# A change to a kernel

A Trainium2 kernel in raw Bass. Each change is traced through the code before it is run; then its result is given, and at the end why.

## The inputs

From the reference program:

~~~python
D_MODEL = 2048
BATCH = 1
SEQ = 256
DEPTH = 1
HEAD_DIM = 128
MIX_WIDTH = D_MODEL
A_HEADS = MIX_WIDTH // (2 * HEAD_DIM)
B_HEADS = MIX_WIDTH // (2 * HEAD_DIM)
A_WIDTH = A_HEADS * HEAD_DIM
B_WIDTH = B_HEADS * HEAD_DIM
DIFF_DIM = HEAD_DIM // 2
IN_WIDTH = 3 * A_WIDTH + 3 * B_WIDTH
DILATED_CONFIGS = ((128, 1), (512, 4), (2048, 16))
ROPE_THETA = 500000.0
ROPE_FRACTION = 4
D_FF = ((-(-8 * D_MODEL // 3) + 255) // 256) * 256
Q_BLOCK = 128
RMS_EPS = 1e-6
SUBLN_EPS = 1e-5
NEG_INF = -1e30
RET_HEADS = 4
RET_HEAD_DIM = 256
RET_WIDTH = RET_HEADS * RET_HEAD_DIM
RET_CHUNK = 128
RET_ROPE_THETA = 10000.0
MOBA_HEADS = 8
MOBA_HEAD_DIM = 128
MOBA_WIDTH = MOBA_HEADS * MOBA_HEAD_DIM
MOBA_BLOCK = 256
MOBA_TOPK = 3
MOBA_Q_CHUNK = 64
ROT_DIM = MOBA_HEAD_DIM // 4
D_FF_2 = 5632
CONV_WIDTH = 3
EPS = 1e-6
IN_SIZES = (RET_WIDTH, RET_WIDTH, RET_WIDTH, RET_WIDTH,
            MOBA_WIDTH, MOBA_WIDTH, MOBA_WIDTH,
            D_MODEL, D_MODEL)
def setup_inputs(seed=0):
    out = dict(first_inputs(seed))
    for name, value in second_inputs(seed + 1).items():
        if name != "x":
            out[name + "_2"] = value
    return out
def setup_inputs(seed=0):
    import zlib
    import numpy as np
    out = dict(_drawn_inputs(seed))
    spreads = {}
    factors = {'lambda_qk': 8.0,
     'subln': 3.861,
     'norm_ffn': 3.301,
     'ret_norm_w_2': 3.313,
     'conv_b_2': 8.0}
    for name, (base, spread) in spreads.items():
        noise = np.random.default_rng([zlib.crc32(name.encode()), seed]).standard_normal(out[name].shape)
        drawn = base * np.exp(spread * noise) if base else spread * noise
        out[name] = __import__('jax').numpy.asarray(drawn.astype(out[name].dtype))
    for name, factor in factors.items():
        out[name] = (out[name] * factor).astype(out[name].dtype)
    return out
~~~

## The kernel

This version passes the check below. Parts that the changes do not touch are left out, as marked.

~~~python
from collections import namedtuple
from contextlib import ExitStack
import numpy as np
import concourse.bass as bass
from concourse import mybir
from concourse.alu_op_type import AluOpType as ALU
F32 = mybir.dt.float32
F32R = mybir.dt.float32r
ACT = mybir.ActivationFunctionType
AX_X = mybir.AxisListType.X
P = 128
S = 256
TOK = S // P
D = 2048
KD = D // P
N = 512
C = 4
Q = D // N
FF = 5632
NF = FF // N
HD = 128
RD = 256
RING = 4
LEAD = RING - 1
# ... lines 25 to 45 left out
S_FORMS = {"P5": 0, "P6": 1, "P7": 2, "P3": 3}
RAW_SLOTS = 6
# ... lines 48 to 104 left out
UNITS = {("round", r): Unit(2, 3, 2) if KIND[r] == "R" else Unit(0, 1, 1) for r in UNIT_ROUNDS}
UNITS.update({("merge", n): Unit(0, 1, 2) for n in UNIT_MERGES})
def complete(order):
    parts = {"zeta": ("P3", "E73", "U2", "U3", "P6", "E46"), "epsilon": ("P5", "E5", "U2", "U3", "P7", "E73"),
# ... lines 109 to 134 left out
def attention_steps():
# ... lines 136 to 141 left out
    steps = {0: early(1, 7),
             1: [DOWN_T[0] + k for k in range(4)] + [STEP[("round", 2), f"v{k}"] for k in range(3)],
             2: early(3, 9),
             3: [ROUND_T[3] + 10 + k for k in range(9)],
             6: early(7, 7),
             7: [MERGE_T[0] + k for k in range(7)]}
    steps[4] = [ROUND_T[5] + 1 + k for k in range(6)]
    steps[5] = [STEP[("round", 5), name] for name in ("U3", "G3", "P4")] + early(6, 3)
    return {(r, t): s for r, ts in steps.items() for s, t in enumerate(ts)}
# ... lines 151 to 157 stand in the diff
G_ATTN1, G_FFN1, G_ATTN2, G_FFN2, G_FINAL, G_RET, G_SUBLN = 0, 16, 32, 48, 64, 80, 88
N_GAINS = 89
def keys_of(kind, qt):
    return (qt + 1) * P if kind == "M" else S
Load = namedtuple("Load", "weight row col slot release")
Step = namedtuple("Step", "slot count")
Sum = namedtuple("Sum", "count slot other other_count made name after")
def plan_weights():
    loads, steps, sums, more_free = [], [], {}, {}
    free = [-1] * RAW_SLOTS
    count = [0] * RAW_SLOTS
    def load(weight, row, col, release, slots=RING):
# ... lines 170 to 176 stand in the diff
    def project(weight, cols):
        for col in cols:
            for j in range(Q):
                tile(weight, j * N, col)
    def down(weight, row):
        for n in range(Q):
            tile(weight, row, n * N)
    def with_products(order, a_weight, a_col, b_weight, b_col, down_weight=None, down_row=0, slots=RING):
        b = len(steps)
        at = {name: b + k for k, name in enumerate(order)}
# ... lines 187 to 243 left out
        for weight in ("w_ret_up_2", "w_moba_up_2"):
# ... lines 245 to 251 left out
    count = 0
# ... lines 253 to 256 left out
def plan_pairs():
    count = [0, 0]
# ... lines 259 to 306 left out
        else:
            alternate([("merge", n, j) for j in range(4)], first)
        if n:
            alternate([("merge_down", n - 1, m) for m in range(Q)], 1 - last)
    alternate([("merge_down", Q - 1, m) for m in range(Q)], 1 - last)
    ffn(2, 1 - last)
    return pairs
def turn_bank(i, which, half):
    return 0 if i == NF - 1 and (which, half) == ("a", 1) else 3
def plan_misc_banks():
    used = [0] * 4
    before = {}
    def piece(key, banks):
        before[key] = {b: used[b] for b in banks}
        for b in banks:
            used[b] += 1
    def xt(phase, q):
        piece(("xt", phase, q), (0, 1) if q % 2 == 0 else (2, 3))
    def attention(r, s):
        if KIND[r] == "R":
            if 0 <= s < 2:
                piece(("scores", r, s), (s,))
            if 1 <= s < 3:
                piece(("values", r, s - 1), (s + 1,))
            if s == 5:
                piece(("out", r), (2, 3))
            return
        if 2 <= s < 6:
            piece(("probs", r, s - 2), (2,))
        if 0 <= s < 4:
            piece(("scores", r, s), (0, 1) if KIND[r] == "B" else (0,))
        if 3 <= s < 7:
            piece(("values", r, s - 3), (3,))
        if KIND[r] == "B" and s == 8:
            piece(("out", r), (2, 3))
    def steps(t0, t1):
# ... lines 343 to 349 left out
                    piece(("turn", r, turn_steps(r).index(t)), (0, 1))
# ... lines 351 to 378 left out
def build(nc, ins, out):
# ... lines 380 to 385 left out
    w_hi = place("w_hi", [P, RING, C, N], F32R, base + 32 * KB)
    w_lo = place("w_lo", [P, RING, C, N], F32R, base + 64 * KB)
    x = place("x", [P, TOK, D], F32, base + 96 * KB)
    xt_hi = place("xt_hi", [P, KD, S], F32R, base + 112 * KB)
    xt_lo = place("xt_lo", [P, KD, S], F32R, base + 128 * KB)
# ... lines 391 to 460 left out
    at = ph + 75 * KB
# ... lines 462 to 467 left out
    ident = small("ident", P)
    gains = small("gains", N_GAINS)
# ... lines 470 to 490 left out
    acc = ctx.enter_context(nc.psum_tensor("acc", [P, 2, TOK, N], F32))
    misc = ctx.enter_context(nc.psum_tensor("misc", [P, 4, N], F32))
    def sem(name):
        return ctx.enter_context(nc.semaphore(name))
    raw_ready = [sem(f"raw_ready{i}") for i in range(RAW_SLOTS)]
    hi_ready = sem("hi_ready")
    lo_ready = sem("lo_ready")
    first_hi_ready = sem("first_hi_ready")
    first_lo_ready = sem("first_lo_ready")
    tile_used = sem("tile_used")
# ... lines 501 to 506 stand in the diff
    tables_loaded = sem("tables_loaded")
    lam_loaded = sem("lam_loaded")
    tables2_loaded = sem("tables2_loaded")
    row_loaded = sem("final_row_loaded")
    stored = sem("stored")
# ... lines 512 to 516 left out
    xt_turned = sem("xt_turned")
    xt_hi_done = sem("xt_hi_done")
# ... lines 519 to 571 left out
    before = plan_misc_banks()
    loads, steps, sums, more_free = plan_weights()
    pairs = plan_pairs()
    def raw_tile(slot):
        return raw[:, slot] if slot < RING else raw_more[:, slot - RING]
    def pair_of(key):
        return pairs[key][0]
    def group_read(eng, key):
        pair, count = pairs[key]
        eng.wait_ge(pair_read[pair], count + 1)
    def bank_read(eng, key, b):
        eng.wait_ge(drained[b], before[key][b] + 1)
# ... lines 584 to 606 left out
    def tile_of(w, row, col):
        return w[bass.ds(row, C * P), bass.ds(col, N)].rearrange("(c p) n -> p c n", p=P)
    def part(r):
        return r % 2
    orr = out.rearrange("b (a p) d -> a p (b d)", p=P)
    block = ctx.enter_context(nc.Block())
# ... lines 613 to 623 stand in the diff
                sp.wait_ge(lo_ready, ld.release + 1)
            sp.dma_start(raw_tile(ld.slot), tile_of(ins[ld.weight][0], ld.row, ld.col)).then_inc(
                raw_ready[ld.slot], 16)
        for tok in range(TOK):
            for q in (2, 3):
                cols = slice(q * N, (q + 1) * N)
                sp.wait_ge(out_dve_ready, 2 * tok + q - 1)
                sp.dma_start(orr[tok][:, cols], x[:, tok, cols]).then_inc(stored, 16)
        sp.wait_ge(stored, 16 * Q * TOK)
    @block.gpsimd
# ... lines 634 to 639 stand in the diff
        pool.wait_ge(tile_used, 1)
        load(mask_a[:], ins["mask_a"], tables_loaded)
        load(mult_a[:], ins["mult_a"], tables_loaded)
        load(taps[:], ins["taps"], tables_loaded)
        pool.wait_ge(tile_used, FFN1_T + 1)
        load(final_row[:], ins["norm_final"].partition_broadcast(P), row_loaded)
# ... lines 646 to 650 left out
        pool.wait_ge(lo_ready, more_free[1] + 1)
        load(decay[:], ins["decay"], tables2_loaded)
        load(rope_r[:], ins["rope_r"], tables2_loaded)
        load(causal[:], ins["causal"], tables2_loaded)
        for i in range(1, NF):
            if i == NF - 1:
                pool.wait_ge(tile_used, STEP[("ffn2", i), "P4"] + 1)
                load(final_row[:], ins["final_norm_w_2"].partition_broadcast(P), row_loaded)
            for n in range(Q):
                group_read(pool, ("ffn2_down", i - 1, n))
                k = n % 2
                pool.dma_start(x[:, :, n * N:(n + 1) * N], staged[k][:], accum_op=ALU.add).then_inc(staged_added[k], 16)
    @block.tensor
    def _(pe):
# ... lines 665 to 670 stand in the diff
                    between()
                for j in range(C):
                    if t < FIRST:
                        pe.wait_ge(first_lo_ready, C * t + j + 1)
                    nc.tensor.matmul(bank, hi[:, j, :], w_hi[:, t % RING, j, :], start=first and j == 0, stop=False,
                                     skip_group_check=shared)
                    nc.tensor.matmul(bank, hi[:, j, :], w_lo[:, t % RING, j, :], start=False, stop=False,
                                     skip_group_check=shared)
# ... lines 679 to 684 stand in the diff
                for j in range(2):
                    nc.tensor.matmul(bank, hi[:, j, :], w_hi[:, t % RING, j0 + j, :], start=new and j == 0, stop=False,
                                     skip_group_check=True)
                    nc.tensor.matmul(bank, hi[:, j, :], w_lo[:, t % RING, j0 + j, :], start=False, stop=False,
                                     skip_group_check=True)
                    end = nc.tensor.matmul(bank, lo[:, j, :], w_hi[:, t % RING, j0 + j, :], start=False, stop=True,
                                           skip_group_check=True)
            end.then_inc(tile_used, 1)
        def both(banks, a_hi, a_lo):
            return [(bank, a_hi[:, :, tok * P:(tok + 1) * P], a_lo[:, :, tok * P:(tok + 1) * P])
                    for tok, bank in enumerate(banks)]
        def pair_banks(pair):
            return [acc[:, pair, tok, :] for tok in range(TOK)]
        def pair_free(key):
            pair, count = pairs[key]
            if count:
                pe.wait_ge(pair_read[pair], count)
        def bank_free(b, use):
            if isinstance(use, int) and use == 0:
                return
            pe.wait_ge(drained[b], use)
        def banks_free(key):
            for b, use in before[key].items():
                bank_free(b, use)
        def turn(src, banks):
            for j in range(C):
                for tok in range(TOK):
                    end = nc.tensor.transpose(
                        misc[:, banks[j // 2], (j % 2) * S + tok * P:(j % 2) * S + (tok + 1) * P],
                        src[:, tok, j * P:(j + 1) * P], ident[:, :])
            return end
        def turn_half(src, half, bank):
            for j in (2 * half, 2 * half + 1):
                for tok in range(TOK):
                    end = nc.tensor.transpose(misc[:, bank, j % 2 * S + tok * P:j % 2 * S + (tok + 1) * P],
                                              src[:, tok, j * P:(j + 1) * P], ident[:, :])
            return end
        def xt_piece(phase, q):
            if phase == 0:
                pe.wait_ge(x_loaded[q], 16)
            else:
                x_quarter(pe, {1: 1, 2: 2, 3: 4}[phase], q)
            banks_free(("xt", phase, q))
            banks = (0, 1) if q % 2 == 0 else (2, 3)
            turn(x[:, :, q * N:(q + 1) * N], banks).then_inc(xt_turned, 1)
        def xt_ready(phase, q):
            for b, use in before[("xt", phase, q)].items():
                pe.wait_ge(drained[b], use + 1)
        def attention(t):
            for r in range(8):
                s = attention_part(r, t)
                q_t, k_t, v, probs, p_t = (qt1, kt1, v1, probs1, pt1) if r < 4 else (qt2, kt2, v2, probs2, pt2)
                if KIND[r] == "R":
                    if 0 <= s < 2:
                        h = s
                        if h == 0:
                            for j in range(2):
                                for b in (0, 1):
                                    pe.wait_ge(drained[b], before[("turn", r, j)][b] + 1)
# ... lines 744 to 751 left out
                    if 1 <= s < 3:
# ... lines 753 to 755 left out
                        pe.wait_ge(drained[h], before[("scores", r, h)][h] + 1)
# ... lines 757 to 762 left out
                    if s == 5:
                        pe.wait_ge(y_normed, r - 1)
                        banks_free(("out", r))
                        turn(ret_o, (2, 3)).then_inc(y_turned, 1)
                    continue
                if 2 <= s < 6:
# ... lines 769 to 771 left out
                    src = probs[:, h % 2, 0] if r < 4 else probs[:, h % 2]
                    for kt in range(TOK):
                        for qt in range(TOK):
                            if kt * P >= keys_of(KIND[r], qt):
                                continue
                            at = kt * S + (qt - kt if KIND[r] == "M" else qt) * P
# ... lines 778 to 780 left out
                if 0 <= s < 4:
                    h = s
                    if h == 0:
                        for j in range(2):
                            for b in (0, 1):
                                pe.wait_ge(drained[b], before[("turn", r, j)][b] + 1)
# ... lines 787 to 801 left out
                if 3 <= s < 7:
# ... lines 803 to 805 left out
                    pe.wait_ge(drained[2], before[("probs", r, h)][2] + 1)
# ... lines 807 to 824 left out
                if KIND[r] == "B" and s == 8:
                    pe.wait_ge(y_normed, r - 1)
                    banks_free(("out", r))
                    turn(ybuf, (2, 3)).then_inc(y_turned, 1)
        def stage_turn(t):
            for r in range(8):
                if t in turn_steps(r):
# ... lines 832 to 835 left out
                    if j and ("round", r) in UNITS and KIND[r] != "R":
                        src = stage1_k if r < 4 else stage2_k
                    else:
                        src = stage1 if r < 4 else stage2
                    turn(src, (0, 1)).then_inc(stage_turned, 1)
        def small_pieces(t):
# ... lines 842 to 844 left out
                xt_piece(0, t + 2)
            for phase, t_last in ((1, DOWN_T[3]), (3, MERGE_T[Q])):
                if 1 <= t - t_last < 5:
                    xt_piece(phase, t - t_last - 1)
        def project(t0, key, phase=None, a=(xt_hi, xt_lo), tiles=Q, after=None, wait=None, between=None):
            pair_free(key)
# ... lines 851 to 857 stand in the diff
                         first=j == 0, last=j == tiles - 1, between=between if j == 0 else None)
                if after:
                    after(t0 + j)
        def down(t0, what, i, a_hi, a_lo, after=None):
            for n in range(Q):
                key = (what, i, n)
# ... lines 864 to 868 left out
        def pair_step(t, name, n, forms, s_hi, s_lo, banks, opened, free):
# ... lines 870 to 890 left out
            if name in WIDE_FORMS:
                parts = []
                for letter, form, j0 in WIDE_FORMS[name]:
                    new = start(letter)[0]
                    if isinstance(form, tuple):
                        cs, rows = slice(2 * C + 2 * form[1], 2 * C + 2 * form[1] + 2), (first, second)[form[0]]
                        hi, lo = xt_hi[:, cs, rows], xt_lo[:, cs, rows]
                    else:
                        pe.wait_ge(wide_lo_done, 1 if t < FFN2_T else 2)
                        hi, lo = wide_hi[:, form], wide_lo[:, form]
# ... lines 901 to 906 left out
            if name in S_FORMS:
                pe.wait_ge(s_lo_done, forms)
                hi, lo = s_hi[:, S_FORMS[name]], s_lo[:, S_FORMS[name]]
            else:
                cs = slice(0, C) if name == "P1" else slice(C, 2 * C)
                rows = second if name == "P4" else first
                hi, lo = xt_hi[:, cs, rows], xt_lo[:, cs, rows]
            products(t, [(banks[letter], hi, lo)], first=new, shared=True)
        def ffn_iteration(ffn, i, s_hi, s_lo, ready, after, within=None):
# ... lines 916 to 919 left out
            banks = {"alpha": alpha, "beta": beta, "gamma": gamma, "zeta": zeta, "epsilon": epsilon}
# ... lines 921 to 924 left out
            for k, name in enumerate(order_of(ffn, i)):
                t = STEP[stage, name]
                if name[0] == "D":
# ... lines 928 to 931 left out
                    products(t, both(pair_banks(pair_of(key)), *((ht_hi, ht_lo) if ffn == 1 else (h2_hi, h2_lo))),
                             between=within and within.get(name))
# ... lines 934 to 936 left out
        def pair_of_columns(stage, after):
            a_key, b_key = unit_keys(stage)
            bank = UNITS[stage].bank
            beta, gamma = pair_banks(pair_of(a_key))
            zeta, epsilon = pair_banks(pair_of(b_key))
            banks = {"alpha": misc[:, bank, :], "beta": beta, "gamma": gamma, "zeta": zeta, "epsilon": epsilon}
            free = {"alpha": lambda: banks_free(("unit", stage)), "beta": lambda: pair_free(a_key),
                    "zeta": lambda: pair_free(b_key), "epsilon": lambda: pair_free(b_key)}
            opened = set()
            for name in pair_order(stage):
                t = STEP[stage, name]
# ... lines 948 to 955 stand in the diff
                project(ROUND_T[r] + 4 * g, ("round", r, g), phase if g == 0 else None, after=small_pieces,
                        between=(lambda: xt_piece(0, 1)) if (r, g) == (0, 0) else None)
        def unit_round(r, after):
            if KIND[r] == "R":
                for g in range(2):
                    project(ROUND_T[r] + 4 * g, ("round", r, g), 2 if r == 4 and g == 0 else None, after=after)
# ... lines 962 to 965 left out
        def y_ready(i):
            if KIND[i] == "B":
                for b in (2, 3):
                    pe.wait_ge(drained[b], before[("out", i)][b] + 1)
            else:
                pe.wait_ge(drained[3], before[("values", i, 3)][3] + 1)
# ... lines 972 to 984 left out
        def hid_turn(i):
            pe.wait_ge(hid_ready, i + 1)
            banks_free(("ffn1", i))
            turn(hid, (0, 1)).then_inc(hid_turned, 1)
# ... lines 989 to 1021 left out
        def ret_ready():
            for r in (4, 5):
                for b in (2, 3):
                    pe.wait_ge(drained[b], before[("out", r)][b] + 1)
        def moba_ready():
            pe.wait_ge(drained[3], before[("values", 7, 3)][3] + 1)
# ... lines 1028 to 1038 left out
        def merged_turn(n):
            pe.wait_ge(merged_ready, n + 1)
            banks_free(("merge", n))
            turn(sig_moba, (0, 1)).then_inc(merged_turned, 1)
        def merge_down(t, n, after=None, a=(mg_hi, mg_lo)):
# ... lines 1044 to 1101 left out
        for tok in range(TOK):
# ... lines 1103 to 1116 left out
    def _(act):
# ... lines 1118 to 1133 left out
        def copy(dst, src, scale=1.0, func=ACT.Copy, **kw):
            return nc.scalar.activation(dst, src, func, scale=scale, **kw)
# ... lines 1136 to 1143 left out
        def xt_hi_piece(phase, q):
            act.wait_ge(xt_turned, 4 * phase + q + 1)
            gain = {0: gains[:, G_ATTN1:], 1: gains[:, G_FFN1:], 2: gain2[:, :], 3: gains[:, G_FFN2:]}[phase]
            banks = (0, 1) if q % 2 == 0 else (2, 3)
            for j in range(C):
                end = copy(xt_hi[:, C * q + j, :], misc[:, banks[j // 2], (j % 2) * S:(j % 2 + 1) * S],
                           gain[:, C * q + j:C * q + j + 1])
                if j % 2:
                    end.then_inc(xt_hi_done, 1)
# ... lines 1153 to 1162 left out
        def attention(t):
            for r in range(8):
# ... lines 1165 to 1168 left out
                if KIND[r] == "R":
                    if 1 <= s < 3:
                        h = s - 1
                        act.wait_ge(values_done, HEAD0[r] + h + 1)
                        for qt in range(TOK):
                            src = misc[:, 2 + h, qt * RD:(qt + 1) * RD]
# ... lines 1175 to 1217 left out
                if 0 <= s < 4:
# ... lines 1219 to 1221 left out
                    if KIND[r] == "B":
                        if h >= 2:
                            act.wait_ge(probs_turned, n - 1)
                        for c in range(2):
# ... lines 1226 to 1231 left out
                            end.then_inc(drained[c], 1)
# ... lines 1233 to 1239 left out
                if 3 <= s < 7:
                    h = s - 3
                    act.wait_ge(values_done, HEAD0[r] + h + 1)
                    if KIND[r] == "B":
                        copy(ybuf[:, :, h * HD:(h + 1) * HD],
                             misc[:, 3, 0:S].rearrange("p (a b) -> p a b", a=TOK)).then_inc(drained[3], 1)
                    else:
# ... lines 1247 to 1250 left out
                        copy(dst, misc[:, 3, 0:S]).then_inc(yhi_done, 1)
                if KIND[r] == "B" and s == 6:
                    act.wait_ge(drained[3], before[("values", r, 3)][3] + 1)
# ... lines 1254 to 1266 left out
        def pair_read_by_act(t, name, order, n, scale, banks, dst_a, dst_b, a_free, b_free):
            alpha, epsilon = banks
            if name == last_of(order, "P1", "E1"):
                act.wait_ge(tile_used, t + 1)
                a_free()
                copy(dst_a[:, 0, :], alpha, scale[:, 0:1]).then_inc(p1_copied, 1)
            if name == last_of(order, "P5", "E5"):
                act.wait_ge(tile_used, t + 1)
                b_free()
                copy(dst_b[:, 0, :], epsilon, scale[:, 0:1]).then_inc(p5_copied, 1)
            if name == last_of(order, "P7", "E73"):
                act.wait_ge(tile_used, t + 1)
                copy(dst_a[:, 1, :], alpha, scale[:, 1:2]).then_inc(p7_copied, 1)
# ... lines 1280 to 1306 left out
        def projections(t):
            for r in range(8):
                rs = rstd[:, 0, :] if r < 4 else rstd[:, 3, :]
                plain = r not in UNIT_ROUNDS
                for j in range(2):
# ... lines 1312 to 1315 left out
                    if t == turn_steps(r)[j]:
                        act.wait_ge(stage_turned, 2 * r + j + 1)
                        dst = (qt1, kt1)[j] if r < 4 else (qt2, kt2)[j]
                        copy(dst[:, 0:2, :], misc[:, 0, :].rearrange("p (a b) -> p a b", a=2)).then_inc(drained[0], 1)
                if (plain or KIND[r] != "R") and t == (ROUND_T[r] + 11 if plain else STEP[("round", r), "v3"]):
                    read_group(t, ("round", r, 2), v1 if r < 4 else v2, rs)
        def start(t):
            if t in (0, 1):
                for q in (2 * t, 2 * t + 1):
                    act.wait_ge(x_loaded[q], 16)
# ... lines 1326 to 1333 left out
        def pieces(t):
# ... lines 1335 to 1337 left out
            projections(t)
            for phase, t_last in ((1, DOWN_T[3]), (3, MERGE_T[Q])):
                if 1 <= t - t_last < 5:
                    xt_hi_piece(phase, t - t_last - 1)
                if 0 <= t - t_last < 4:
                    zn = {1: 1, 3: 4}[phase]
# ... lines 1344 to 1354 stand in the diff
                xt_hi_piece(0, t + 2)
            split(t + LEAD)
            pieces(t)
            if ROUNDS_1 and t == 5:
                s_hi_piece("rounds1", sa_hi, sa_sum)
        def stage_quarter(ffn, i, t, n):
            key = (f"ffn{ffn}_down", i - 1, n)
            m = Q * (i - 1) + n if ffn == 1 else Q * (NF - 1 + i - 1) + n
            act.wait_ge(tile_used, t + 1)
            if m > 1:
                act.wait_ge(staged_added[m % 2], 16 * (m // 2))
            copy(staged[m % 2][:], acc[:, pair_of(key)]).then_inc(pair_read[pair_of(key)], 1)
# ... lines 1367 to 1384 left out
        for k in range(8):
# ... lines 1386 to 1393 left out
            if k == 4:
                s_hi_piece("ffn1", s1_hi, s_sum)
                act.wait_ge(wide_sum_ready, 1)
                copy(wide_hi[:], wide_sum[:]).then_inc(wide_hi_done, 1)
# ... lines 1398 to 1485 left out
        def last_tap(i, which, half):
# ... lines 1487 to 1490 left out
            bank = turn_bank(i, which, half)
            for j in (2 * half, 2 * half + 1):
                col = i * C + ((which == "b") * FF // P + j)
# ... lines 1494 to 1502 left out
        for k in range(8):
# ... lines 1504 to 1512 left out
            if k == 4:
                s_hi_piece("ffn2", s2_hi, s_sum)
                act.wait_ge(wide_sum_ready, 2)
                copy(wide_hi[:], wide_sum[:]).then_inc(wide_hi_done, 1)
# ... lines 1517 to 1522 left out
        for i in range(1, NF):
            wide = "E1" in order_of(2, i)
            for k, name in enumerate(order_of(2, i)):
# ... lines 1526 to 1537 left out
                if k == (4 if i == 1 else 2):
                    act.wait_ge(tile_used, STAGE_T["ffn2", i])
# ... lines 1540 to 1552 left out
        for tok in range(TOK):
# ... lines 1554 to 1560 left out
            for q in range(2):
                xs = x[:, tok, q * N:(q + 1) * N]
                copy(xs, xs, rstd[:, 5, tok:tok + 1]).then_inc(out_act_ready, 1)
# ... lines 1564 to 1568 left out
    def _(dve):
# ... lines 1570 to 1574 left out
        def weight_sum(t):
            form = sums[t]
            dve.wait_ge(raw_ready[form.other], form.other_count)
            if form.after is not None:
                dve.wait_ge(lo_ready, form.after + 1)
            mine, other = raw_tile(form.slot), raw_tile(form.other)
            low, high = slice(0, 2), slice(2, C)
            if form.name == "E5":
                nc.vector.tensor_tensor(mine[:, low], other[:, low], mine[:, low], ALU.subtract).then_inc(sum_ready, 1)
            elif form.name == "E46":
                nc.vector.tensor_tensor(mine[:, low], other[:, high], mine[:, low], ALU.subtract).then_inc(sum_ready, 1)
                dve.wait_ge(sum_ready, form.count - 1)
                nc.vector.tensor_tensor(mine[:, high], mine[:, high], mine[:, low], ALU.subtract).then_inc(sum_ready, 1)
            elif form.name == "E73":
                nc.vector.tensor_tensor(mine[:, low], mine[:, high], mine[:, low], ALU.subtract).then_inc(sum_ready, 1)
            else:
                nc.vector.tensor_tensor(mine, other, mine, ALU.subtract).then_inc(sum_ready, 1)
        def split(t):
# ... lines 1593 to 1597 left out
            if t not in sums:
                dve.wait_ge(raw_ready[steps[t].slot], steps[t].count)
            if t < FIRST:
                for j in range(C):
                    dve.wait_ge(first_hi_ready, C * t + j + 1)
                    nc.vector.tensor_tensor(w_lo[:, t, j], raw_tile(steps[t].slot)[:, j], w_hi[:, t, j].bitcast(F32),
                                            ALU.subtract).then_inc(first_lo_ready, 1)
                dve.wait_ge(first_lo_ready, C * (t + 1))
                dve.sem_inc(lo_ready, 1)
# ... lines 1607 to 1609 left out
            nc.vector.tensor_tensor(w_lo[:, t % RING, rows], raw_tile(steps[t].slot)[:, rows],
                                    w_hi[:, t % RING, rows].bitcast(F32), ALU.subtract).then_inc(lo_ready, 1)
        def minus_hi(dst, src, hi, gain=None):
            if gain is None:
                return nc.vector.tensor_tensor(dst, src, hi.bitcast(F32), ALU.subtract)
            return nc.vector.scalar_tensor_tensor(out=dst, in0=src, scalar=gain, in1=hi.bitcast(F32),
                                                  op0=ALU.mult, op1=ALU.subtract)
        def xt_lo_piece(phase, q):
            gain = {0: gains[:, G_ATTN1:], 1: gains[:, G_FFN1:], 2: gain2[:, :], 3: gains[:, G_FFN2:]}[phase]
# ... lines 1619 to 1625 stand in the diff
                if j % 2:
                    end.then_inc(drained[banks[j // 2]], 1)
        def pair_read_by_dve(t, name, order, n, scale, banks, dst_a, dst_b, read):
            alpha, beta, gamma, zeta, epsilon = banks
            def plus(dst, bank, tok):
                return nc.vector.scalar_tensor_tensor(out=dst, in0=bank, scalar=scale[:, tok:tok + 1], in1=dst,
# ... lines 1632 to 1635 left out
            if name == last_of(order, "P6", "E46"):
                dve.wait_ge(p5_copied, n)
                dve.wait_ge(tile_used, t + 1)
                plus(dst_b[:, 0, :], alpha, 0).then_inc(p6_added, 1)
            blocks = complete(order).get(name, ())
            if "zeta" in blocks:
                dve.wait_ge(p6_added, n)
                dve.wait_ge(tile_used, t + 1)
                done(plus(dst_b[:, 0, :], zeta, 0), "zeta")
            if "epsilon" in blocks:
                dve.wait_ge(p7_copied, n)
                dve.wait_ge(tile_used, t + 1)
                done(nc.vector.scalar_tensor_tensor(out=dst_b[:, 1, :], in0=epsilon, scalar=scale[:, 1:2],
                                                    in1=dst_a[:, 1, :], op0=ALU.mult, op1=ALU.add), "epsilon")
            if "beta" in blocks:
                dve.wait_ge(p1_copied, n)
                dve.wait_ge(tile_used, t + 1)
                done(plus(dst_a[:, 0, :], beta, 0), "beta")
            if "gamma" in blocks:
                dve.wait_ge(p7_copied, n)
                dve.wait_ge(tile_used, t + 1)
                done(plus(dst_a[:, 1, :], gamma, 1), "gamma")
        def pair_of_columns(t, front=False):
# ... lines 1659 to 1663 left out
            bank = UNITS[stage].bank
            banks = (misc[:, bank, :], *pair_tiles(a_key), *pair_tiles(b_key))
            read = {"epsilon": pair_read[pair_of(b_key)], "gamma": pair_read[pair_of(a_key)]}
            pair_read_by_dve(t, name, pair_order(stage), nth(stage), scale, banks, *pair_results(stage), read)
            if name == "P7":
                dve.wait_ge(p7_copied, nth(stage))
                dve.sem_inc(drained[bank], 1)
        def s_sums(phase, xt_phase, a_all, dst):
# ... lines 1672 to 1681 left out
            nc.vector.tensor_tensor(dst[:, 3], a12, dst[:, 1], ALU.subtract).then_inc(s_sum_ready, 1)
        def s_lo_piece(phase, lo, hi, src):
            dve.wait_ge(s_hi_done, S_PHASES.index(phase) + 1)
            nc.vector.tensor_tensor(lo[:], src[:], hi[:].bitcast(F32), ALU.subtract).then_inc(s_lo_done, 1)
        def wide_sums(xt_phase):
# ... lines 1687 to 1695 left out
            nc.vector.tensor_tensor(wide_sum[:, 3], a12, wide_sum[:, 1], ALU.subtract).then_inc(wide_sum_ready, 1)
        def wide_lo_piece(count):
            dve.wait_ge(wide_hi_done, count)
            nc.vector.tensor_tensor(wide_lo[:], wide_sum[:], wide_hi[:].bitcast(F32), ALU.subtract).then_inc(wide_lo_done, 1)
        def add_group(t, key):
            pair, n = pair_of(key), key[-1]
            dve.wait_ge(tile_used, t + 1)
            xs = x[:, :, n * N:(n + 1) * N]
            nc.vector.tensor_tensor(xs, acc[:, pair], xs, ALU.add).then_inc(pair_read[pair], 1)
# ... lines 1705 to 1749 left out
        def attention(t):
            for r in range(8):
# ... lines 1752 to 1821 left out
                def maximum():
# ... lines 1823 to 1833 left out
                    else:
# ... lines 1835 to 1843 left out
                        end.then_inc(drained[0], 1)
                        dve.wait_ge(drained[0], before[("scores", r, h)][0] + 1)
# ... lines 1846 to 1857 left out
                if KIND[r] != "B" and 3 <= s < 7:
                    h = s - 3
                    dve.wait_ge(yhi_done, HEAD0[r] + h + 1 - (12 if r > 5 else 0))
                    if r < 4:
                        slot = r % Y_SLOTS
# ... lines 1863 to 1866 left out
                    end.then_inc(drained[3], 1)
# ... lines 1868 to 1879 left out
                if KIND[r] == "B" and s == 8:
                    slot = r % Y_SLOTS
                    for b in range(2):
                        dve.wait_ge(out_hi_done, 2 * (r - 2) + b + 1)
                        minus_hi(yt_lo[:, slot, 2 * b:2 * b + 2, :],
                                 misc[:, 2 + b, :].rearrange("p (a b) -> p a b", a=2),
                                 yt_hi[:, slot, 2 * b:2 * b + 2, :], sub8[:, 0:1]).then_inc(drained[2 + b], 1)
        def projections(t):
            for r in range(8):
                for j in range(2):
                    if t == rope_step(r, j):
                        rope(r, j)
                    if t == turn_steps(r)[j]:
                        dve.wait_ge(stage_turned, 2 * r + j + 1)
                        dst = (qt1, kt1)[j] if r < 4 else (qt2, kt2)[j]
                        nc.vector.tensor_copy(dst[:, 2:4, :],
                                              misc[:, 1, :].rearrange("p (a b) -> p a b", a=2)).then_inc(drained[1], 1)
# ... lines 1897 to 1918 left out
        def pieces(t):
            start(t)
            pair_of_columns(t)
            attention(t)
            projections(t)
            residual(t)
            for phase, t_last in ((1, DOWN_T[3]), (3, MERGE_T[Q])):
                if 1 <= t - t_last < 5:
# ... lines 1927 to 1936 stand in the diff
        for t in range(FFN1_T):
            if t in (0, 1):
                xt_lo_piece(0, t + 2)
            pair_of_columns(t, front=True)
            if softmax_step(t):
                pieces(t)
            split(t + LEAD)
# ... lines 1944 to 1949 left out
        def gated(t):
            group_read(dve, ("ffn1", 0, "a"))
            dve.wait_ge(tile_used, t + 1)
# ... lines 1953 to 1959 left out
            dve.sem_inc(hid_ready, 1)
        def results_read(ffn, i, t, name, dst_a, dst_b):
            stage = (f"ffn{ffn}", i)
            alpha, epsilon = pair_tiles((*stage, "sums"))
            banks = (alpha, misc[:, 0, :], misc[:, 1, :], misc[:, 2, :], epsilon)
            read = {"zeta": drained[2], "epsilon": pair_read[pair_of((*stage, "sums"))], "beta": drained[0],
                    "gamma": drained[1]}
# ... lines 1967 to 1973 left out
        def hid_lo_half(i, half):
            dve.wait_ge(hid_hi_done, 2 * i + half + 1)
            rows = slice(2 * half, 2 * half + 2)
            minus_hi(ht_lo[:, rows, :], misc[:, 3, :].rearrange("p (a b) -> p a b", a=2),
                     ht_hi[:, rows, :]).then_inc(drained[3], 1)
        def hid_lo(i, hi=ht_hi, lo=ht_lo):
            for b in range(2):
                dve.wait_ge(hid_hi_done, i * 2 + b + 1)
                minus_hi(lo[:, 2 * b:2 * b + 2, :], misc[:, b, :].rearrange("p (a b) -> p a b", a=2),
                         hi[:, 2 * b:2 * b + 2, :]).then_inc(drained[b], 1)
# ... lines 1984 to 2069 left out
        def merged_lo(n, hi=mg_hi, lo=mg_lo):
# ... lines 2071 to 2101 left out
        def taps_on(i, which, half):
            col = 0 if which == "a" else 1
# ... lines 2104 to 2117 left out
        def product_lo(i, hi=h2_hi, lo=h2_lo):
# ... lines 2119 to 2172 left out
        for tok in range(TOK):
# ... lines 2174 to 2217 left out
        "ident": np.eye(P, dtype=f32), "mask_a": by_tile(off(times > 0)), "mult_a": by_tile(times),
# ... lines 2219 to 2223 left out
def kernel(**inputs):
# ... lines 2225 to 2234 left out
    ins = {n: nc.dram_tensor(f"in_{n}", a.shape, mybir.dt.from_np(a.dtype), kind="ExternalInput").ap()
# ... lines 2236 to 2240 left out
~~~

## The check

Each version is built for the chip and then run in the instruction-level simulator with its race detector on. The run must end, and the outputs must be finite and agree with the reference within bounds. A version can fail by a data race, a semaphore race, a deadlock, NaN or inf, wrong values, a read of memory that it has not written, or a refusal by the build. The simulator fills memory that was never written with NaN and refuses most reads of bytes that still belong to an earlier tile.

## Change 1, to the kernel above

~~~diff
--- before.py
+++ after.py
@@ -151,7 +151,7 @@
 ATTENTION_STEP = attention_steps()
 def attention_part(r, t):
     return ATTENTION_STEP.get((r, t), -9)
-WARM_UP = 14
+WARM_UP = 10, 4
 FIRST = 2
 DMA_SCRATCH = 1024
 Y_SLOTS = 2
@@ -170,7 +170,7 @@
         slot = min(range(slots), key=lambda k: free[k])
         loads.append(Load(weight, row, col, slot, free[slot]))
         free[slot] = release
-        count[slot] += 1
+        count[slot] += len(loads) > 1
         return Step(slot, 16 * count[slot])
     def tile(weight, row, col):
         steps.append(load(weight, row, col, len(steps)))
@@ -501,6 +501,9 @@
     pair_read = [sem("pair0_read"), sem("pair1_read")]
     drained = [sem(f"misc{b}_drained") for b in range(4)]
     x_loaded = [sem(f"x_loaded{q}") for q in range(Q)]
+    first_rows_loaded = [sem(f"first_rows{j}_loaded") for j in range(C)]
+    first_xt_hi_done = sem("first_xt_hi_done")
+    first_xt_ready = sem("first_xt_ready")
     ident_loaded = sem("ident_loaded")
     gains_loaded = sem("gains_loaded")
     ropes_loaded = sem("ropes_loaded")
@@ -613,11 +616,19 @@
     @block.sync
     def _(sp):
         xr = ins["x"].rearrange("b (a p) d -> p (b a) d", p=P)
-        sp.dma_start(ident[:, :], ins["ident"]).then_inc(ident_loaded, 16)
-        sp.dma_start(gains[:, :], ins["gains"]).then_inc(gains_loaded, 16)
         def load_x(q):
             sp.dma_start(x[:, :, q * N:(q + 1) * N], xr[:, :, q * N:(q + 1) * N]).then_inc(x_loaded[q], 16)
+        load_x(0)
+        sp.dma_start(ident[:, :], ins["ident"]).then_inc(ident_loaded, 16)
+        ld = loads[0]
+        first_tile = tile_of(ins[ld.weight][0], ld.row, ld.col)
+        for j in range(C):
+            sp.dma_start(raw_tile(ld.slot)[:, j], first_tile[:, j]).then_inc(first_rows_loaded[j], 16)
+            if j == 0:
+                sp.dma_start(gains[:, :], ins["gains"]).then_inc(gains_loaded, 16)
         for k, ld in enumerate(loads):
+            if k == 0:
+                continue
             if k < RING:
                 load_x(k)
             if ld.release >= 0:
@@ -634,6 +645,7 @@
     def _(pool):
         def load(dst, src, signal):
             pool.dma_start(dst, src).then_inc(signal, 16)
+        pool.wait_ge(x_loaded[1], 16)
         load(rope_a[:], ins["rope_a"], ropes_loaded)
         load(rope_b[:], ins["rope_b"], ropes_loaded)
         load(lq, ins["lambda_qk"].partition_broadcast(P)[:, 0], lam_loaded)
@@ -665,6 +677,9 @@
         def products(t, parts, first=True, last=True, shared=False, between=None, signal=tile_used):
             if t >= FIRST:
                 pe.wait_ge(lo_ready, t + 1)
+            if t == 0:
+                first_products(parts, between)
+                return
             firsts = first if isinstance(first, list) else [first] * len(parts)
             for (bank, hi, lo), first in zip(parts, firsts):
                 if between is not None and bank is parts[-1][0]:
@@ -679,6 +694,17 @@
                     end = nc.tensor.matmul(bank, lo[:, j, :], w_hi[:, t % RING, j, :], start=False,
                                            stop=last and j == C - 1, skip_group_check=shared)
             end.then_inc(signal, 1)
+        def first_products(parts, between):
+            for j in range(C):
+                pe.wait_ge(first_xt_ready, j + 1)
+                pe.wait_ge(first_lo_ready, j + 1)
+                for bank, hi, lo in parts:
+                    nc.tensor.matmul(bank, hi[:, j, :], w_hi[:, 0, j, :], start=j == 0, stop=False)
+                    nc.tensor.matmul(bank, hi[:, j, :], w_lo[:, 0, j, :], start=False, stop=False)
+                    end = nc.tensor.matmul(bank, lo[:, j, :], w_hi[:, 0, j, :], start=False, stop=False)
+                if j == 1:
+                    between()
+            end.then_inc(tile_used, 1)
         def wide_products(t, parts):
             pe.wait_ge(lo_ready, t + 1)
             for bank, hi, lo, j0, new in parts:
@@ -851,7 +877,7 @@
             if wait:
                 wait()
             for j in range(tiles):
-                if phase is not None:
+                if phase is not None and (phase, j) != (0, 0):
                     xt_ready(phase, j)
                 cs = slice(C * j, C * (j + 1))
                 products(t0 + j, both(pair_banks(pair_of(key)), a[0][:, cs], a[1][:, cs]),
@@ -948,8 +974,10 @@
                 pair_step(t, name, nth(stage), s_done(stage), sa_hi, sa_lo, banks, opened, free)
                 after(t)
         pe.wait_ge(ident_loaded, 16)
+        for _ in range(WARM_UP[0]):
+            nc.tensor.transpose(acc[:, 0, 0, 0:P], ident[:, :], ident[:, :])
         xt_piece(0, 0)
-        for _ in range(WARM_UP):
+        for _ in range(WARM_UP[1]):
             nc.tensor.transpose(acc[:, 0, 0, 0:P], ident[:, :], ident[:, :])
         def block_round(r, phase, groups):
             for g in range(groups):
@@ -1344,11 +1372,19 @@
                     x_quarter(act, zn, t - t_last)
                     for tok in range(TOK):
                         square_sum(zn, tok, t - t_last)
-        act.wait_ge(gains_loaded, 16)
+        def first_hi():
+            for j in range(C):
+                act.wait_ge(first_rows_loaded[j], 16)
+                copy(w_hi[:, 0, j], raw_tile(steps[0].slot)[:, j]).then_inc(first_hi_ready, 1)
+                if j == 0:
+                    act.wait_ge(gains_loaded, 16)
+                    act.wait_ge(xt_turned, 1)
+                copy(xt_hi[:, j, :], misc[:, j // 2, j % 2 * S:(j % 2 + 1) * S],
+                     gains[:, G_ATTN1 + j:G_ATTN1 + j + 1]).then_inc(first_xt_hi_done, 1)
+        first_hi()
         copy(sub8[:, :], gains[:, G_SUBLN:G_SUBLN + 1], 1.0 - LAM_INIT).then_inc(sub8_done, 1)
-        for t in range(LEAD):
-            if t < 2:
-                xt_hi_piece(0, t)
+        xt_hi_piece(0, 1)
+        for t in range(1, LEAD):
             split(t)
         for t in range(FFN1_T):
             if t in (0, 1):
@@ -1619,7 +1655,7 @@
             banks = (0, 1) if q % 2 == 0 else (2, 3)
             for j in range(C):
                 if j % 2 == 0:
-                    dve.wait_ge(xt_hi_done, 2 * (4 * phase + q) + j // 2 + 1)
+                    dve.wait_ge(xt_hi_done, 2 * (4 * phase + q) + j // 2 - 1)
                 c = C * q + j
                 end = minus_hi(xt_lo[:, c, :], misc[:, banks[j // 2], (j % 2) * S:(j % 2 + 1) * S],
                                xt_hi[:, c, :], gain[:, c:c + 1])
@@ -1927,10 +1963,23 @@
                     xt_lo_piece(phase, t - t_last - 1)
         def softmax_step(t):
             return any(KIND[r] != "R" and attention_part(r, t) >= 0 for r in range(8))
+        def first_lo():
+            for j in range(C):
+                dve.wait_ge(first_hi_ready, j + 1)
+                nc.vector.tensor_tensor(w_lo[:, 0, j], raw_tile(steps[0].slot)[:, j], w_hi[:, 0, j].bitcast(F32),
+                                        ALU.subtract).then_inc(first_lo_ready, 1)
+                dve.wait_ge(first_xt_hi_done, j + 1)
+                minus_hi(xt_lo[:, j, :], misc[:, j // 2, j % 2 * S:(j % 2 + 1) * S], xt_hi[:, j, :],
+                         gains[:, G_ATTN1 + j:G_ATTN1 + j + 1]).then_inc(first_xt_ready, 1)
+                if j % 2:
+                    dve.wait_ge(first_xt_ready, j + 1)
+                    dve.sem_inc(drained[j // 2], 1)
+            dve.wait_ge(first_lo_ready, C)
+            dve.sem_inc(lo_ready, 1)
         dve.wait_ge(gains_loaded, 16)
-        for t in range(LEAD):
-            if t < 2:
-                xt_lo_piece(0, t)
+        first_lo()
+        xt_lo_piece(0, 1)
+        for t in range(1, LEAD):
             split(t)
         link(nc.vector.tensor_tensor(gain2[:, :], gains[:, G_FINAL:G_FINAL + KD], gains[:, G_ATTN2:G_ATTN2 + KD],
                                      ALU.mult))
~~~

### Trace

1. Hunks in order.
 - `WARM_UP = 10, 4`: two counts of warm-up transposes.
 - `count[slot] += len(loads) > 1`: the first load no longer counts on its `raw_ready` semaphore.
 - New semaphores: four `first_rows_loaded`, `first_xt_hi_done`, `first_xt_ready`.
 - SP: x quarter 0, ident, then weight tile 0 as four row DMAs with gains after row 0; `k == 0` is skipped.
 - Pool: waits for `x_loaded[1]` before the ropes.
 - PE: tile 0 goes to `first_products`; `xt_ready(0, 0)` is dropped; warm-ups are split around `xt_piece(0, 0)`.
 - ACT: `first_hi` fills `w_hi[:, 0, j]` and `xt_hi[:, j]` from misc banks 0 and 1.
 - DVE: the `xt_hi_done` threshold drops by 2; `first_lo` fills `w_lo[:, 0, j]` and `xt_lo[:, j]` from the same banks and raises `drained[0]`, `drained[1]` and `lo_ready`.

2. Raw counts. At load 0, `len(loads)` is already 1 after the append, so the addition is False and `steps[0].count` is 0. Load 1 gives 16 on slot 1, and the second load of slot 0 gives 16. SP posts nothing to `raw_ready[0]` for load 0, so the second load brings it to exactly 16. The zero count would matter only in `split(0)`, and both engines now start at `range(1, LEAD)`. The counts agree.

3. Reuse of raw slot 0. Its next load waits `lo_ready` at 1. DVE raises that with `dve.wait_ge(first_lo_ready, C)` before `dve.sem_inc(lo_ready, 1)`. Each DVE subtraction waited `first_hi_ready` at j+1, so the ACT reads of the raw rows are finished too.

4. SP start. Is any x quarter lost? `load_x(0)` is explicit, and k = 1, 2, 3 issue quarters 1 to 3 before weight loads whose release is -1. `first_tile[:, j]` is [128, 512], matching `raw_tile(0)[:, j]`. Pool's added wait is met by k = 1, which waits on no compute engine.

5. PE start. `ident_loaded` precedes ten transposes into `acc[:, 0, 0, 0:P]`. `xt_piece(0, 0)` then waits `x_loaded[0]`, writes banks 0 and 1 and raises `xt_turned` to 1. Four more transposes go to acc. The first matmul of each bank has `start` at j = 0, which overwrites.

6. `first_products`, j = 0 to 3. It waits `first_xt_ready` and `first_lo_ready` at j+1. The DVE instructions raising those waited `first_xt_hi_done` and `first_hi_ready`, so all four operands are written. Two accumulation groups stay open, but `pair_banks` gives them separate 2 KiB banks. Only one `start` falls on each, so no written-bit is cleared mid-sum. `stop=False` suits tile 0, since `last` is true only at tile 3. `between` is the lambda for round (0, 0) and is not None.

7. Deadlock? After j = 1, PE runs `xt_piece(0, 1)`, whose banks 2 and 3 have use 0. ACT's `xt_hi_piece(0, 1)` needs `xt_turned` 2, but follows all four trips of `first_hi`, which need only `xt_turned` 1. DVE's `first_lo` depends on ACT's loop only. No cycle appears.

8. Shifted threshold. For phase 0, q = 1, DVE waits 2·1+0−1 = 1, then 2; ACT posts 1 and 2 there, because quarter 0 now posts to another semaphore. For phase 1, q = 0 the waits are 7 and 8, after six posts from phase 0. Any use of `xt_hi_done` in lines left out cannot be checked.

9. Reuse of banks 0 and 1. `xt_piece(0, 2)` waits `drained[0]` and `drained[1]` at 1. DVE raises each after `first_xt_ready` reaches 2 or 4, and its own instructions waited for ACT at those counts. PE's later writes are therefore ordered after both readers.

10. Are the two readers ordered against each other within a bank? ACT's chunk j comes from `misc[:, j // 2, ...]`, so j = 0 and 1 share bank 0, and j = 2 and 3 share bank 1. The former path posted `xt_hi_done` only at odd j and made DVE wait for that before touching the bank: all ACT reads of a bank preceded DVE's first one.

11. The new path posts `first_xt_hi_done` after every chunk. At count 1, DVE may run `minus_hi(xt_lo[:, 0, :], misc[:, 0, 0:256])`. ACT meanwhile goes on to `w_hi[:, 0, 1]` and then `copy(xt_hi[:, 1, :], misc[:, 0, 256:512])`. Between those, ACT waits only on `first_rows_loaded[1]`, a DMA. It never waits on DVE. Both read bank 0 over all 128 partitions with nothing between them.

12. Could timing keep them apart? Using the Trainium skill's VectorE page, count from the completion of `w_hi[0]` with x already turned. ACT takes about 0.36 µs for `xt_hi[0]` and 0.61 µs for `w_hi[1]`, then reads bank 0 from about 0.97 to 1.33 µs. DVE spends about 0.69 µs on the 512-element `w_lo[0]`, then reads bank 0 for about 0.39 µs, to about 1.08 µs. The windows meet in this estimate. A late x transpose or late row DMA could separate them, but no semaphore does.

13. Is read against read a fault? The Trainium skill's PSUM page says that two different engines on one bank and quadrant collide, a ScalarE read with a VectorE read included, even on disjoint columns. The hardware raises an error and readers can get wrong data. Bank 1 repeats the pattern: DVE at j = 2 against ACT at j = 3.

14. Remaining places. `sub8` follows ACT's gains wait. DVE waits gains before `first_lo`. `xt_ready(0, 1)` still waits `drained[2]` and `drained[3]`. Six semaphores are added, and the total cannot be formed from the printed lines. The remaining DVE instructions take one PSUM input each, which is legal.

15. Weighing. Values, counts and progress close. The open fault is the unordered ACT and DVE access to misc bank 0, then bank 1, in the first tile. It is reached before any output exists and is a PSUM bank conflict. The doubt is whether the simulator's detector reports two reads; if it does not, the version should pass. The likelier forecast is a bank conflict reported as a data race.

Verdict before the run: it fails with a data race (chance of passing: 43 in 100).

### Result

The version failed with a data race.

~~~text
PsumBankConflict: PSUM bank conflict (core 0): DVE READ(misc) and the earlier Activation READ(misc) both use PSUM bank 4, partitions 0-31, and nothing orders them: the earlier instruction is Activation instruction #4 and engine DVE is only synchronized with Activation instructions through #2.
Prior Instruction I-14098 : ACT Activation out=[dt.float32r@xt_hi_53_set+256:[[4096, 128], [1, 256]]] in=[dt.float32@misc_set+256:[[2048, 128], [1, 256]], 0, dt.float32@gains_124_set+1:[[89, 128], [1, 1]], 0] func=ActivationFunctionType.Copy  update:S[first_xt_hi_done]++1
Current Instruction I-17341 : DVE TensorScalarPtr wait:S[first_xt_hi_done]>=1 out=[dt.float32r@xt_lo_54_set:[[4096, 128], [1, 256]]] in=[dt.float32@misc_set:[[2048, 128], [1, 256]], dt.float32@gains_124_set:[[89, 128], [1, 1]], dt.float32@xt_hi_53_set:[[4096, 128], [1, 256]]] op0=AluOpType.mult reverse0=False op1=AluOpType.subtract reverse1=False apply_transpose=False is_tensor_scalar_addr=False is_scalar_tensor_tensor=True is_tensor_tensor_scan=False negate_second_output=False  update:S[first_xt_ready]++1
~~~

## Trying a fix

Step 11 found this. Activation #4 is `xt_hi` chunk 1, reading misc+256; DVE's chunk 0 read waits `first_xt_hi_done` at 1, hence synchronized only through #2. PSUM bank 4 is misc bank 0. DVE must wait for each bank's second ACT copy, bank 1 included.

~~~diff
--- before.py
+++ after.py
@@ -1969,5 +1969,5 @@
                 nc.vector.tensor_tensor(w_lo[:, 0, j], raw_tile(steps[0].slot)[:, j], w_hi[:, 0, j].bitcast(F32),
                                         ALU.subtract).then_inc(first_lo_ready, 1)
-                dve.wait_ge(first_xt_hi_done, j + 1)
+                dve.wait_ge(first_xt_hi_done, 2 * (j // 2) + 2)
                 minus_hi(xt_lo[:, j, :], misc[:, j // 2, j % 2 * S:(j % 2 + 1) * S], xt_hi[:, j, :],
                          gains[:, G_ATTN1 + j:G_ATTN1 + j + 1]).then_inc(first_xt_ready, 1)
~~~

The waits become 2, 2, 4 and 4, so both ACT reads of a misc bank precede DVE's first. ACT's loop waits on nothing from DVE, so no cycle appears, and its four posts reach the last count. Row loads, the other hand-offs and sums stay as they were. The remaining risk is a second fault hidden by the first, likely in left-out users of `xt_hi_done` or in a later bank hand-off; passing is the likelier outcome. Chance of passing: 88 in 100.

The patched version passed the check.

The run confirms the cure: each `minus_hi` now follows both ACT copies from its misc bank. The second bank's wait was not tested alone, and the patched version was not run on a chip. It gives up overlap: PE's first products now also wait for weight row 1 and ACT's two copies after it, and those at j = 2 wait for row 3. The row loads and the row order of the products stay.

## Why change 1 failed

The deciding rule is in the Trainium skill's PSUM page: two different engines must not access one bank and quadrant at once, two reads at disjoint columns included. Before the change, the odd-j posts of `xt_hi_done` and the even-j waits kept quarter 0's reads apart. On a chip the fault could do harm whenever the reads overlap, with an error, wrong data or both; not run.

The trace in hindsight. The forecast was right. Steps 10 and 11 decided it, and step 13 supplied the rule.

Step 14 is false in "take one PSUM input each": the `w_lo` subtraction reads `raw_tile` and `w_hi`, so it has no PSUM input. Nothing depends on it.

Step 12's overlap stays an estimate, not run. Step 8 left uses of `xt_hi_done` in unprinted lines open; the patched version passed with them as they stand.

The result settles step 15's doubt: the detector does report two reads. The second instance, on bank 1, was not named by the message; the patched version orders it with the same wait.

To carry over. When a handshake between ScalarE and VectorE is made finer than a PSUM bank, check that each later access by the first engine lies in another bank or quadrant, or is ordered against the second engine's accesses: even two reads of disjoint columns in one bank and quadrant conflict.
